# Score matmuls of the head-pair attention loop: high and low query halves stacked over the full 128-row contraction, with the operand layout, splits and counts around them

A Trainium2 kernel in raw Bass, reviewed for correctness before it was run.

## The reference

~~~python
import jax, jax.numpy as jnp
from jax import lax
import numpy as np
D_MODEL = 1024
BATCH = 1
SEQ = 512
DEPTH = 1
CHUNK = 64
Q_BLOCK = 128
N_BRANCH = 3
ATTN_HEADS = 8
ATTN_HEAD_DIM = 64
ATTN_WIDTH = ATTN_HEADS * ATTN_HEAD_DIM
POOL_WINDOWS = (2, 4, 8, 16)
POOL_GROUPS = 4
POOL_WIDTH = 512
POOL_GROUP_DIM = POOL_WIDTH // POOL_GROUPS
CONV_WIDTH = 512
CONV_K = 3
FFN_HIDDEN = -(-(8 * D_MODEL) // (3 * 256)) * 256
RMS_EPS = 1e-6
NEG_INF = -1e30
IN_SPLITS = (ATTN_WIDTH, ATTN_WIDTH, ATTN_WIDTH, ATTN_HEADS, POOL_WIDTH,
             CONV_WIDTH, CONV_WIDTH, CONV_WIDTH, N_BRANCH * D_MODEL)
IN_COLS = sum(IN_SPLITS)
IN_SPLIT_POINTS = tuple(int(p) for p in np.cumsum(IN_SPLITS)[:-1])
kernel_name = "hybrid_fox_pool_shortconv_gated_block"
def rms_norm(x, g):
    xf = x.astype(jnp.float32)
    y = xf * lax.rsqrt(jnp.mean(xf * xf, axis=-1, keepdims=True) + RMS_EPS)
    return (y * g.astype(jnp.float32)).astype(x.dtype)
def forgetting_attention(q, k, v, f_logit, b_f):
    B, S, H, Dh = q.shape
    log_f = jax.nn.log_sigmoid((f_logit + b_f).astype(jnp.float32))
    F = jnp.cumsum(log_f, axis=1)
    F_k = F.transpose(0, 2, 1)
    nblk = S // Q_BLOCK
    q_blocks = q.reshape(B, nblk, Q_BLOCK, H, Dh).swapaxes(0, 1)
    F_q_blocks = F.reshape(B, nblk, Q_BLOCK, H).swapaxes(0, 1)
    q_pos_blocks = jnp.arange(S, dtype=jnp.int32).reshape(nblk, Q_BLOCK)
    k_pos = jnp.arange(S, dtype=jnp.int32)
    scale = Dh ** -0.5
    def one_block(args):
        q_i, F_q_i, pos_i = args
        logits = jnp.einsum('bqhd,bkhd->bhqk', q_i, k).astype(jnp.float32) * scale
        decay = F_q_i.transpose(0, 2, 1)[..., :, None] - F_k[..., None, :]
        mask = k_pos[None, :] <= pos_i[:, None]
        logits = jnp.where(mask, logits + decay, NEG_INF)
        p = jax.nn.softmax(logits, axis=-1)
        return jnp.einsum('bhqk,bkhd->bqhd', p.astype(v.dtype), v)
    out = lax.map(one_block, (q_blocks, F_q_blocks, q_pos_blocks))
    return out.swapaxes(0, 1).reshape(B, S, H * Dh)
def multiscale_pool(u, pool_w, pool_scale):
    B, S, C = u.shape
    uf = u.astype(jnp.float32)
    c0 = jnp.pad(jnp.cumsum(uf, axis=1), ((0, 0), (1, 0), (0, 0)))
    n_avail = jnp.arange(1, S + 1, dtype=jnp.float32)[:, None]
    outs = []
    for g, w in enumerate(POOL_WINDOWS):
        sl = slice(g * POOL_GROUP_DIM, (g + 1) * POOL_GROUP_DIM)
        cg = c0[..., sl]
        lag = jnp.pad(cg, ((0, 0), (w, 0), (0, 0)))[:, :S + 1]
        mean = (cg - lag)[:, 1:] / jnp.minimum(n_avail, float(w))
        outs.append(mean - uf[..., sl])
    d = jnp.stack(outs, axis=2).astype(u.dtype)
    y = jnp.einsum('bsgc,gcd->bsgd', d, pool_w).reshape(B, S, C)
    return y * pool_scale
def short_gated_conv(v, gate_b, gate_c, conv_w):
    C = v.shape[-1]
    z = gate_c * v
    y = lax.conv_general_dilated(z, conv_w[:, None, :], window_strides=(1,),
                                 padding=[(CONV_K - 1, 0)],
                                 dimension_numbers=('NWC', 'WIO', 'NWC'),
                                 feature_group_count=C)
    return gate_b * y
def setup_inputs(seed: int = 0) -> dict:
    key = jax.random.key(seed)
    ks = jax.random.split(key, 18)
    f32 = jnp.float32
    def nrm(k, shape, fan_in):
        return jax.random.normal(k, shape, f32) * (fan_in ** -0.5)
    return {
        "x": jax.random.normal(ks[0], (BATCH, SEQ, D_MODEL), f32),
        "attn_norm": 1.0 + 0.05 * jax.random.normal(ks[1], (DEPTH, D_MODEL), f32),
        "w_in": nrm(ks[2], (DEPTH, D_MODEL, IN_COLS), D_MODEL),
        "b_forget": jax.random.uniform(ks[3], (DEPTH, ATTN_HEADS), f32, 1.0, 4.0),
        "b_gate": 0.1 * jax.random.normal(ks[4], (DEPTH, N_BRANCH * D_MODEL), f32),
        "w_proj_attn": nrm(ks[5], (DEPTH, ATTN_WIDTH, D_MODEL), ATTN_WIDTH),
        "pool_w": nrm(ks[6], (DEPTH, POOL_GROUPS, POOL_GROUP_DIM, POOL_GROUP_DIM), POOL_GROUP_DIM),
        "pool_scale": 1.0 + 0.1 * jax.random.normal(ks[7], (DEPTH, POOL_WIDTH), f32),
        "w_proj_pool": nrm(ks[8], (DEPTH, POOL_WIDTH, D_MODEL), POOL_WIDTH),
        "conv_w": nrm(ks[9], (DEPTH, CONV_K, CONV_WIDTH), CONV_K),
        "w_proj_conv": nrm(ks[10], (DEPTH, CONV_WIDTH, D_MODEL), CONV_WIDTH),
        "w_out": nrm(ks[11], (DEPTH, D_MODEL, D_MODEL), D_MODEL),
        "ffn_norm": 1.0 + 0.05 * jax.random.normal(ks[12], (DEPTH, D_MODEL), f32),
        "w_gate_up": nrm(ks[13], (DEPTH, D_MODEL, 2 * FFN_HIDDEN), D_MODEL),
        "w_down": nrm(ks[14], (DEPTH, FFN_HIDDEN, D_MODEL), FFN_HIDDEN),
        "final_norm": 1.0 + 0.05 * jax.random.normal(ks[15], (D_MODEL,), f32),
    }
def reference(x, attn_norm, w_in, b_forget, b_gate, w_proj_attn, pool_w, pool_scale,
              w_proj_pool, conv_w, w_proj_conv, w_out, ffn_norm, w_gate_up, w_down,
              final_norm):
    B, S, D = x.shape
    for l in range(DEPTH):
        h = rms_norm(x, attn_norm[l])
        proj = h @ w_in[l]
        q, k, v, f_logit, u, cv, cb, cc, g = jnp.split(proj, IN_SPLIT_POINTS, axis=-1)
        heads = (B, S, ATTN_HEADS, ATTN_HEAD_DIM)
        y_a = forgetting_attention(q.reshape(heads), k.reshape(heads), v.reshape(heads),
                                   f_logit, b_forget[l]) @ w_proj_attn[l]
        y_b = multiscale_pool(u, pool_w[l], pool_scale[l]) @ w_proj_pool[l]
        y_c = short_gated_conv(cv, cb, cc, conv_w[l]) @ w_proj_conv[l]
        gates = jax.nn.sigmoid(g + b_gate[l]).reshape(B, S, N_BRANCH, D)
        mixed = gates[..., 0, :] * y_a + gates[..., 1, :] * y_b + gates[..., 2, :] * y_c
        x = x + mixed @ w_out[l]
        h = rms_norm(x, ffn_norm[l])
        a, b = jnp.split(h @ w_gate_up[l], 2, axis=-1)
        x = x + (jax.nn.silu(a) * b) @ w_down[l]
    return rms_norm(x, final_norm)
_drawn_inputs = setup_inputs
def setup_inputs(seed=0):
    import zlib
    import numpy as np
    out = dict(_drawn_inputs(seed))
    spreads = {}
    factors = {}
    for name, (base, spread) in spreads.items():
        noise = np.random.default_rng([zlib.crc32(name.encode()), seed]).standard_normal(out[name].shape)
        drawn = base * np.exp(spread * noise) if base else spread * noise
        out[name] = __import__('jax').numpy.asarray(drawn.astype(out[name].dtype))
    for name, factor in factors.items():
        out[name] = (out[name] * factor).astype(out[name].dtype)
    return out
~~~

## The kernel before

This version passed the check below.

Parts that the change does not touch are left out, as marked.

~~~python
from contextlib import ExitStack
import concourse.bass as bass
from concourse import mybir
ALU = mybir.AluOpType
ACT = mybir.ActivationFunctionType
F32 = mybir.dt.float32
F32R = mybir.dt.float32r
I32 = mybir.dt.int32
AX_X = mybir.AxisListType.X
P = 128
SLOTS = 3
UB = 8
EPS = 1e-6
NEG_INF = -1e30
STAGES = [("norm", 1, 0), ("front", 1, 5), ("pair", 4, 6), ("mix", 4, 9), ("out", 1, 8),
          ("ffn_first", 1, 2), ("ffn", 7, 6), ("down_a", 3, 3), ("down_a_end", 1, 2),
          ("down_b", 3, 3), ("down_b_end", 1, 2)]
RAISED = {
    "free0": dict(norm=1, front=2, pair=2, mix=2, out=2, ffn_first=1, ffn=1, down_b_end=1),
    "free1": dict(norm=1, front=2, pair=2, mix=2, out=2, ffn_first=1, ffn=1, down_b_end=1),
    "free2": dict(norm=1, front=3, pair=2, mix=2, out=2, ffn=1, down_a_end=1),
    "free3": dict(norm=1, front=3, pair=5, mix=2, out=2, ffn=1, down_a_end=1),
    "free4": dict(norm=1, front=2, pair=4, mix=2, out=2, ffn=1, down_b_end=1),
    "free5": dict(norm=1, front=2, pair=4, mix=1, out=2, ffn=1, down_b_end=1),
    "free6": dict(norm=1, front=2, pair=4, mix=1, out=2, ffn_first=1, down_a_end=1),
    "free7": dict(norm=2, front=2, pair=2, out=2, down_a_end=1),
    "full0": dict(norm=1, out=2, down_b_end=1), "full1": dict(norm=1, out=2, down_b_end=1),
    "full2": dict(norm=1, front=2, out=2, down_a_end=1),
    "full3": dict(norm=1, front=3, pair=5, out=1),
    "full4": dict(norm=1, front=2, pair=4, out=2, down_b_end=1),
    "full5": dict(norm=1, front=2, pair=4, out=2, down_b_end=1),
    "full6": dict(norm=1, front=2, pair=4, out=2, ffn_first=1, down_a_end=1),
    "full7": dict(norm=2, front=2, pair=2, out=1, down_a_end=1),
    "op_hi": dict(norm=8, front=8, pair=14, mix=2, out=8, ffn_first=1, ffn=3),
    "op_lo": dict(front=4, pair=1, mix=2, ffn_first=1, ffn=3),
    "scalar_tile": dict(norm=12, front=2, out=8, ffn_first=3, ffn=3, down_a_end=4,
                        down_b_end=16),
    "vector_tile": dict(norm=8, front=2, pair=1, mix=2, ffn_first=3, ffn=3, down_b_end=16),
    "row_max": dict(pair=2), "exp_done": dict(pair=2), "probs": dict(pair=2),
    "vector_step": dict(norm=19, front=23, pair=15, mix=2, ffn_first=6, ffn=3, down_b_end=9),
}
def stage_of(name):
    first = 0
    for s, times, units in STAGES:
        if s == name:
            return first, units
        first += times * units
def count(what, stage, i, k):
    before = 0
    for s, times, _ in STAGES:
        if s == stage:
            return before + i * RAISED[what].get(s, 0) + k
        before += times * RAISED[what].get(s, 0)
def unit(stage, i, j):
    first, per = stage_of(stage)
    return first + j + i * per, (first + j) % SLOTS
def loads_before(stage, i, j):
    first, per = stage_of(stage)
    return (first + j) // SLOTS + 1 + i * (per // SLOTS)
def hybrid_block(nc, x, attn_norm, w_in, b_forget, b_gate, w_proj_attn, pool_w, pool_scale,
                 w_proj_pool, conv_w, w_proj_conv, w_out, ffn_norm, w_gate_up, w_down,
                 final_norm, out):
    x, out = x[0], out[0]
    S, D = x.shape
    H = b_forget.shape[1]
    AW = w_proj_attn.shape[1]
    HD = AW // H
    FH = w_down.shape[1]
    TB, DB, WB, FB = S // P, D // P, AW // P, FH // P
    POOL_WINDOWS = (2, 4, 8, 16)
    PAD = max(POOL_WINDOWS)
    SCALE = float(HD) ** -0.5
# ... lines 73 to 75 left out
    COL_Q, COL_K, COL_V, COL_F = 0, AW, 2 * AW, 3 * AW
    COL_U = COL_F + H
    COL_CV, COL_CB, COL_CC = COL_U + AW, COL_U + 2 * AW, COL_U + 3 * AW
    COL_G = COL_U + 4 * AW
    V_ATTN, V_FFN, V_GATE = 0, DB, 2 * DB
    V_SCALE = V_GATE + 3 * DB
    V_CONV = V_SCALE + WB
    N_VECS = V_CONV + conv_k * WB
    with ExitStack() as ctx:
        def sb(name, shape, dt=F32):
            return ctx.enter_context(nc.sbuf_tensor(name, shape, dt))
        def sem(name):
            return ctx.enter_context(nc.semaphore(name))
        operands = sb("operands", [P, (DB + FB) * 2 * S], F32R)
        raw = sb("raw", [P, SLOTS, UB * P])
        whi = sb("whi", [P, SLOTS, UB * P], F32R)
        wlo = sb("wlo", [P, SLOTS, UB * P], F32R)
        big_x = sb("big_x", [P, DB * S])
        big_y = sb("big_y", [P, DB * S])
        work = sb("work", [P, 3072])
        ident = sb("ident", [P, P])
        mask = sb("mask", [P, P])
        ones = sb("ones", [P, S])
        vecs = sb("vecs", [P, N_VECS])
        inv16 = sb("inv16", [P, 4, PAD])
        steps16 = sb("steps16", [P, PAD], I32)
        recip16 = sb("recip16", [P, PAD])
        edge = sb("edge", [P, PAD])
        f_rows = sb("f_rows", [P, TB, H])
        stat = sb("stat", [P, 64])
        bias_f = sb("bias_f", [H, 1])
        def opnd(at, blocks):
            return at, at + blocks * S
        H_HI, H_LO = opnd(0, DB)
        BR = [opnd(2 * DB * S + 2 * WB * S * b, WB) for b in range(3)]
        T0 = 2 * DB * S + 6 * WB * S
        Q_HI, Q_LO, K_HI, K_LO, V_HI, V_LO = [T0 + S * j for j in range(6)]
        PT_AT = [0, 4 * P, 7 * P, 9 * P]
        PT_COLS = 11 * P
        PT = [(T0 + 6 * S + 2 * PT_COLS * a, T0 + 6 * S + 2 * PT_COLS * a + PT_COLS)
              for a in range(2)]
        F_HI, F_LO, SEL = PT[0][0], PT[0][0] + S, PT[0][0] + 2 * S
        DF = [(PT[0][0] + S * j, PT[0][0] + S * (j + 1)) for j in (4, 6)]
        PW_HI, PW_LO = PT[0][0] + 8 * S, PT[0][0] + 9 * S
        MX_HI, MX_LO = opnd(T0, DB)
        HID_HI, HID_LO = opnd(2 * DB * S, FB)
        SQUARED, RSQRT = (1, 2, 5, 8), (4, 7, 10, 12)
        VARIANCE, H_ROWS = (1, 2, 4, 6), (3, 5, 7, 8)
        POOL_MAP = ((3, 1, 1), (2, 2, 1), (3, 3, 3), (2, 3, 2))
        def op(at, n=S, rows=slice(0, P)):
            return operands[rows, at:at + n]
        def pt_at(j):
            return PT_AT[j] + (P if j == TB - 1 else 0)
        def opd(at, index, n=S):
            return operands[:, bass.ds(at + index * S, n)]
        def wk(slot, n=S, rows=slice(0, P)):
            return work[rows, slot * S:slot * S + n]
        VT, CV, CB, CY = 0, 1, 2, 3
        GA, ACC, TMP = 0, 3, 4
        A1, SG, B1, HD_ = 0, 1, 2, 3
        JUNK_OUT, JUNK, FG = 5, 2, 4
        cum = work[:, 0:PAD + S]
        diff = work[:, PAD + S:PAD + 2 * S]
        fz = work[0:H, PAD + 2 * S:PAD + 3 * S]
        fe = work[0:H, PAD + 3 * S:PAD + 4 * S]
        fF = work[0:H, PAD + 4 * S:PAD + 5 * S]
        vec_rows = work[0:N_VECS, PAD + 5 * S:PAD + 5 * S + P]
        pw_raw = big_y[:, 0:4 * P]
        L_AT = [0, 3 * P, 6 * P, 9 * P]
        L_COLS = 13 * P
        RSTD, DIAG = big_y[:, 0:S], big_y[:, S:2 * S]
        HALF = D // 2
        DOWN_BANKS = ((6, 7, 2, 3), (4, 5, 0, 1))
        TAIL_TILES = [4 * t for t in range(TB)]
        SS_OUT, SS_DOWN = 48, 56
        def tok(buf, t, c):
            return buf[:, t * D + c * HALF:t * D + (c + 1) * HALF]
        final_g = work[:, FG * S:FG * S + D]
        banks = [ctx.enter_context(nc.psum_tensor(f"bank{b}", [P, S], F32)) for b in range(8)]
# ... lines 155 to 177 left out
        def wait_free(eng, b, stage, i, k):
            eng.wait_ge(free[b], count(f"free{b}", stage, i, k))
        block = ctx.enter_context(nc.Block())
        @block.sync
# ... lines 182 to 279 left out
        def _(pool):
            nc.gpsimd.memset(ident[:], 0.0).then_inc(consts, 1)
            nc.gpsimd.memset(mask[:], 0.0).then_inc(consts, 1)
            nc.gpsimd.memset(op(SEL, H * P, slice(0, H)).bitcast(F32), 0.0).then_inc(consts, 1)
            nc.gpsimd.memset(ones[:], 1.0).then_inc(consts, 1)
            pool.wait_ge(consts, 4)
# ... lines 286 to 298 left out
        def _(pe):
            def begin(b, stage, i, k):
                before = count(f"free{b}", stage, i, k - 1)
                if not (isinstance(before, int) and before == 0):
                    pe.wait_ge(free[b], before)
            def product(b, s, blocks, hi, lo, first, last, width=S, ready=None):
                for n, (wb, k) in enumerate(blocks):
                    if ready is not None:
# ... lines 307 to 316 left out
            def unit_ready(stage, i, j):
                n, s = unit(stage, i, j)
                pe.wait_ge(w_lo, n + 1)
                return s
            def whole(b, stage, i, j, k, hi, lo, ready=None):
                s = unit_ready(stage, i, j)
                begin(b, stage, i, k)
                mm = product(b, s, [(c, c) for c in range(UB)], hi, lo, True, True, ready=ready)
                mm.then_inc(used, 1)
            pe.wait_ge(const_in, 16 * 6)
            pe.wait_ge(consts, 8)
            nc.tensor.transpose(banks[7][:, 0:N_VECS], vec_rows, ident[0:N_VECS, 0:N_VECS]
                                ).then_inc(full[7], 1)
            for t in range(TB):
                pe.wait_ge(vector_tile, count("vector_tile", "norm", 0, H_ROWS[t]))
                for k in range(DB):
                    if t == 0 and k == 7:
# ... lines 334 to 338 left out
            def h_ready(k):
                wait_free(pe, k, "norm", 0, 1 if k < 7 else 2)
            def pool_map(g):
                pe.wait_ge(op_lo, count("op_lo", "front", 0, g + 1))
                if g == 0:
                    pe.wait_ge(pool_w_lo, 1)
                b, use, _ = POOL_MAP[g]
                begin(b, "front", 0, use)
# ... lines 347 to 358 left out
            whole(1, "front", 0, 4, 2, H_HI, H_LO)
            pe.wait_ge(vector_tile, count("vector_tile", "front", 0, 2))
            def spread_f(heads):
                for h in heads:
                    b = 4 + h % 4
                    begin(b, "front", 0, h // 4 + 1)
                    sel = op(SEL + h * P, P, slice(0, H))
                    nc.tensor.matmul(banks[b][:], sel, op(F_HI, S, slice(0, H)),
                                     start=True, stop=False)
                    nc.tensor.matmul(banks[b][:], sel, op(F_LO, S, slice(0, H)),
                                     start=False, stop=True).then_inc(full[b], 1)
            spread_f(range(4))
            begin(3, "front", 0, 2)
            for t in range(TB):
                tr = nc.tensor.transpose(banks[3][:, t * H:(t + 1) * H], fF[:, t * P:(t + 1) * P],
                                         ident[0:H, 0:H])
            tr.then_inc(full[3], 1)
            spread_f(range(4, H))
            pool_map(2)
            pool_map(3)
            with pe.Fori(0, WB) as i:
                whole(0, "pair", i, 0, 1, H_HI, H_LO)
                whole(1, "pair", i, 1, 1, H_HI, H_LO)
                s = unit_ready("pair", i, 2)
                begin(2, "pair", i, 1)
                product(2, s, [(c, c) for c in range(3)], H_HI, H_LO, True, False)
                wait_free(pe, 0, "pair", i, 1)
                wait_free(pe, 1, "pair", i, 1)
                for a in range(2):
                    rows = slice(a * HD, (a + 1) * HD)
                    for b in range(TB):
                        begin(3 + b, "pair", i, a + 1)
                        n = max(b + 1, 2) * P
                        dst = banks[3 + b][:, 0:n]
                        nc.tensor.matmul(dst, op(Q_HI + b * P, P, rows), op(K_HI, n, rows),
                                         start=True, stop=False)
                        nc.tensor.matmul(dst, op(Q_HI + b * P, P, rows), op(K_LO, n, rows),
                                         start=False, stop=False)
                        nc.tensor.matmul(dst, op(Q_LO + b * P, P, rows), op(K_HI, n, rows),
                                         start=False, stop=True).then_inc(full[3 + b], 1)
                product(2, s, [(c, c) for c in range(3, 8)], H_HI, H_LO, False, True
                        ).then_inc(used, 1)
                whole(0, "pair", i, 3, 2, H_HI, H_LO)
                wait_free(pe, 2, "pair", i, 1)
                begin(7, "pair", i, 1)
                for t in range(TB):
                    tr = nc.tensor.transpose(banks[7][:, t * P:(t + 1) * P],
                                             wk(VT)[:, t * P:(t + 1) * P], ident[:])
                tr.then_inc(full[7], 1)
                whole(1, "pair", i, 4, 2, H_HI, H_LO)
                def turn_probs(a):
                    pe.wait_ge(probs, count("probs", "pair", i, a + 1))
                    for j in range(TB):
                        begin(3 + j, "pair", i, 3 + a)
                        for b in range(j, TB):
                            at = a * L_COLS + L_AT[b] + j * P
                            tr = nc.tensor.transpose(banks[3 + j][:, b * P:(b + 1) * P],
                                                     big_y[:, at:at + P], ident[:])
                        tr.then_inc(full[3 + j], 1)
                turn_probs(0)
                s = unit_ready("pair", i, 5)
                begin(2, "pair", i, 2)
                product(2, s, [(c, c) for c in range(4)], H_HI, H_LO, True, False)
                turn_probs(1)
                product(2, s, [(c, c) for c in range(4, 8)], H_HI, H_LO, False, True
                        ).then_inc(used, 1)
                for a, b, k in ((0, 7, 2), (1, 3, 5)):
                    wait_free(pe, 7, "pair", i, 1)
                    for j in range(TB):
                        wait_free(pe, 3 + j, "pair", i, 3 + a)
                    begin(b, "pair", i, k)
                    for j in range(TB):
# ... lines 431 to 441 left out
            with pe.Fori(0, DB // 2) as i:
# ... lines 443 to 450 left out
                whole(1, "mix", i, 1, 1, H_HI, H_LO)
                wait_free(pe, 7, "pair", 3, 2)
                wait_free(pe, 3, "pair", 3, 5)
                project(2, [(0, 3, 1), (1, 4, 1)])
                whole(2, "mix", i, 3, 1, H_HI, H_LO)
                pe.wait_ge(op_lo, count("op_lo", "pair", 3, 1))
                project(4, [(2, 5, 1), (2, 6, 1)])
                whole(0, "mix", i, 5, 2, H_HI, H_LO)
# ... lines 459 to 473 left out
            def turn_x1(c):
                for t in range(TB):
                    wait_free(pe, 4 * c + t, "out", 0, 1)
                for m in range(4 * c, 4 * c + 4):
                    for t in range(TB):
# ... lines 479 to 482 left out
            for j in range(8):
                c, n = j // 4, j % 4
                s = unit_ready("out", 0, j)
                if j == 0:
                    pe.wait_ge(op_lo, count("op_lo", "mix", 3, 1))
                if j == 3:
                    pe.wait_ge(op_lo, count("op_lo", "mix", 3, 2))
                for t in range(TB):
                    if n == 0:
# ... lines 492 to 499 left out
            def x1_part(j, c):
# ... lines 501 to 504 left out
                def split(k):
                    wait_free(pe, k, "out", 0, 2)
                mm = product(j, s, [(k, k) for k in range(4 * c, 4 * c + 4)], H_HI, H_LO,
                             c == 0, c == 1, ready=split)
# ... lines 509 to 514 left out
            x1_part(1, 1)
            pe.wait_ge(vector_tile, count("vector_tile", "ffn_first", 0, 2))
            begin(6, "ffn_first", 0, 1)
            nc.tensor.matmul(banks[6][:], ones[:, 0:P], DIAG, start=True, stop=True
                             ).then_inc(full[6], 1)
            with pe.Fori(0, 7) as i:
                for j in range(3):
                    a = (2 * j + 2) % 6
                    whole(a, "ffn", i, 2 * j, 1, H_HI, H_LO)
                    whole(a + 1, "ffn", i, 2 * j + 1, 1, H_HI, H_LO)
            pe.wait_ge(op_lo, count("op_lo", "ffn", 6, 2))
            for c, part in enumerate("ab"):
                units = [(f"down_{part}", n // 3, n % 3) for n in range(9)]
# ... lines 528 to 530 left out
                for n, (stage, i, j) in enumerate(units[:apart]):
                    s = unit_ready(stage, i, j)
                    if n == 10:
                        pe.wait_ge(op_lo, count("op_lo", "ffn", 6, 3))
                    for t in range(TB):
                        b = DOWN_BANKS[c][t]
# ... lines 537 to 555 left out
        def _(act):
            def split_hi(stage, i, j):
# ... lines 558 to 561 left out
                nc.scalar.copy(whi[:, s, :], raw[:, s, :]).then_inc(w_hi, 1)
            def operand_hi(dst, src, scale=1.0):
                nc.scalar.activation(dst, src, ACT.Copy, scale=scale).then_inc(op_hi, 1)
            def tile(dst, src, func, **kw):
                return nc.scalar.activation(dst, src, func, **kw).then_inc(scalar_tile, 1)
            nc.scalar.preload_act_table_set("natural_log_exp_and_others")
            def square(t):
# ... lines 569 to 597 left out
            def diff_hi(g):
# ... lines 599 to 601 left out
                wait_free(act, (1, 2, 0, 1)[g], "front", 0, (1, 1, 2, 2)[g])
                operand_hi(op(DF[g % 2][0]), diff)
            def copy_f(heads):
                for h in heads:
                    b = 4 + h % 4
                    wait_full(act, b, "front", 0, h // 4 + 1)
                    nc.scalar.copy(big_x[:, h * S:(h + 1) * S], banks[b][:]).then_inc(free[b], 1)
            diff_hi(0)
            split_hi("front", 0, 4)
            pool_out(0)
            diff_hi(1)
            split_hi("front", 0, 5)
            pool_out(1)
            diff_hi(2)
            split_hi("front", 0, 6)
            copy_f(range(4))
            diff_hi(3)
            pool_out(2)
            copy_f(range(4, H))
            split_hi("front", 0, 7)
            pool_out(3)
            with act.Fori(0, WB) as i:
                wait_unit(act, "pair", i, 0)
                operand_hi(op(Q_HI), banks[0][:], SCALE)
                split_hi("pair", i, 3)
                wait_unit(act, "pair", i, 1)
                operand_hi(op(K_HI), banks[1][:])
                split_hi("pair", i, 4)
                for a in range(2):
                    act.wait_ge(row_max, count("row_max", "pair", i, a + 1))
                    for b in range(TB):
                        lg = big_y[:, a * L_COLS + L_AT[b]:a * L_COLS + L_AT[b] + (b + 1) * P]
                        at = 4 * a + b
                        e = nc.scalar.activation(lg, lg, ACT.Exp, bias=stat[:, 16 + at:17 + at],
                                                 accum_out=stat[:, 24 + at:25 + at])
                    e.then_inc(exp_done, 1)
                    if a == 0:
                        wait_unit(act, "pair", i, 2)
                        nc.scalar.copy(wk(VT), banks[2][:]).then_inc(free[2], 1)
                        split_hi("pair", i, 5)
                wait_unit(act, "pair", i, 3)
                nc.scalar.copy(wk(CV), banks[0][:]).then_inc(free[0], 1)
                wait_full(act, 7, "pair", i, 1)
                operand_hi(op(V_HI), banks[7][:])
                split_hi("pair", i, 6)
                wait_unit(act, "pair", i, 4)
                nc.scalar.copy(wk(CB), banks[1][:]).then_inc(free[1], 1)
                split_hi("pair", i, 7)
                for a in range(2):
                    for j in range(TB):
                        wait_full(act, 3 + j, "pair", i, 3 + a)
                        operand_hi(op(PT[a][0] + pt_at(j), S - j * P), banks[3 + j][:, j * P:S])
                for a, b, k in ((0, 7, 2), (1, 3, 5)):
                    rows = slice(a * HD, (a + 1) * HD)
# ... lines 656 to 661 left out
            with act.Fori(0, DB // 2) as i:
                def gate(j, b, k, br, mm):
# ... lines 664 to 668 left out
                    nc.scalar.activation(wk(GA + br), banks[b][:], ACT.Sigmoid,
                                         bias=vecs[:, bass.ds(i * 2 + (V_GATE + br * DB + mm), 1)]
                                         ).then_inc(free[b], 1)
                def merged_hi(mm):
                    act.wait_ge(vector_tile, count("vector_tile", "mix", i, mm + 1))
# ... lines 674 to 724 left out
            nc.scalar.preload_act_table_set("natural_log_exp_and_others")
            act.wait_ge(vector_tile, count("vector_tile", "ffn_first", 0, 1))
            tile(stat[:, 8:12], stat[:, 4:8], ACT.Ln)
            act.wait_ge(scalar_tile, count("scalar_tile", "ffn_first", 0, 1))
            tile(stat[:, 12:16], stat[:, 8:12], ACT.Exp, scale=-0.5)
            nc.scalar.preload_act_table(ACT.Sigmoid)
            wait_full(act, 6, "ffn_first", 0, 1)
            nc.scalar.copy(RSTD, banks[6][:]).then_inc(free[6], 1)
            hidden("ffn_first", 0, 0, 0)
            with act.Fori(0, 7) as i:
# ... lines 735 to 758 left out
        def _(dve):
# ... lines 760 to 764 left out
            def leave():
                want = RAISED["vector_step"].get(where["stage"], 0)
                assert where["steps"] == want, (where, want)
            def step(ins):
                where["steps"] += 1
                ins.then_inc(vector_step, 1)
                dve.wait_ge(vector_step, count("vector_step", where["stage"], where["i"],
                                               where["steps"]))
            def split_lo(stage, i, j):
                n, s = unit(stage, i, j)
                dve.wait_ge(w_hi, n + 1)
                nc.vector.tensor_tensor(wlo[:, s, :], raw[:, s, :], whi[:, s, :].bitcast(F32),
                                        ALU.subtract).then_inc(w_lo, 1)
            def operand_lo(stage, i, k, hi, lo, src, scale=None, bank=None):
                dve.wait_ge(op_hi, count("op_hi", stage, i, k))
                if scale is None:
                    ins = nc.vector.tensor_tensor(lo, src, hi.bitcast(F32), ALU.subtract)
                else:
                    ins = nc.vector.scalar_tensor_tensor(out=lo, in0=src, scalar=scale,
                                                         in1=hi.bitcast(F32), op0=ALU.mult,
                                                         op1=ALU.subtract)
                ins.then_inc(op_lo if bank is None else free[bank], 1)
            def newton(rstd, var, tmp, out):
                step(nc.vector.tensor_tensor(tmp, var, rstd, ALU.mult))
# ... lines 789 to 808 left out
            for t in range(TB):
                if t + 1 < TB:
                    mean_square(t + 1)
                if t == 1:
                    wait_full(dve, 7, "norm", 0, 1)
                    nc.vector.tensor_copy(vecs[:], banks[7][:, 0:N_VECS]).then_inc(free[7], 1)
                    wait_free(dve, 7, "norm", 0, 1)
                ss, var, tmp, rstd = [stat[:, c + t:c + t + 1] for c in (0, 4, 8, 12)]
# ... lines 817 to 819 left out
                nc.vector.tensor_scalar(big_y[:, t * D:(t + 1) * D], big_x[:, t * D:(t + 1) * D],
                                        ss, None, ALU.mult).then_inc(vector_tile, 1)
            split_lo("front", 0, 0)
            for k in range(DB):
# ... lines 824 to 829 left out
            nc.vector.tensor_scalar(fz, banks[0][0:H, :], bias_f[:, 0:1], None, ALU.add
                                    ).then_inc(free[0], 1)
            wait_free(dve, 0, "front", 0, 1)
            nc.vector.scalar_tensor_tensor(out=fe, in0=fz, scalar=-1.0, in1=fz, op0=ALU.mult,
                                           op1=ALU.max).then_inc(vector_tile, 1)
            def pool_diff(g, j, bank, k):
# ... lines 836 to 845 left out
                nc.vector.tensor_tensor(diff[:, 0:PAD], edge[:], banks[bank][:, 0:PAD],
                                        ALU.subtract).then_inc(free[bank], 1)
            def diff_lo(g, k):
                operand_lo("front", 0, k, op(DF[g % 2][0]), op(DF[g % 2][1]), diff)
# ... lines 850 to 877 left out
            dve.wait_ge(op_lo, 3)
            pool_diff(3, 4, 1, 2)
            wait_full(dve, 3, "front", 0, 2)
            nc.vector.tensor_copy(f_rows[:].rearrange("p t h -> p (t h)"), banks[3][:, 0:TB * H]
                                  ).then_inc(free[3], 1)
            diff_lo(3, 6)
            split_lo("front", 0, 6)
            pool_lo(2, 7)
            split_lo("front", 0, 7)
            pool_lo(3, 8)
            for b in range(4, 8):
                wait_full(dve, b, "front", 0, 2)
            for a in range(2):
                for half in PT[a]:
                    zeros = op(half + PT_AT[TB - 1], P).bitcast(F32)
                    step(nc.vector.memset(zeros, 0.0))
            with dve.Fori(0, WB) as i:
                enter("pair", i)
                operand_lo("pair", i, 1, op(Q_HI), op(Q_LO), banks[0][:], SCALE, 0)
                split_lo("pair", i, 3)
                operand_lo("pair", i, 2, op(K_HI), op(K_LO), banks[1][:], None, 1)
                split_lo("pair", i, 4)
                for b in range(3, 8):
                    wait_free(dve, b, "front", 0, RAISED[f"free{b}"]["front"])
                for a in range(2):
                    lg = big_y[:, a * L_COLS:(a + 1) * L_COLS]
                    for b in range(TB):
                        n = (b + 1) * P
                        wait_full(dve, 3 + b, "pair", i, a + 1)
                        nc.vector.scalar_tensor_tensor(
                            out=lg[:, L_AT[b]:L_AT[b] + n],
                            in0=big_x[:, bass.ds(i * (2 * S) + a * S, n)],
                            scalar=f_rows[:, b, bass.ds(i * 2 + a, 1)],
                            in1=banks[3 + b][:, 0:n], op0=ALU.add, op1=ALU.add
                            ).then_inc(free[3 + b], 1)
                    for b in range(TB):
                        wait_free(dve, 3 + b, "pair", i, a + 1)
                    diag = lg.rearrange("p (a c) -> p a c", c=P)[:, 0:13:4, :]
                    step(nc.vector.tensor_tensor(
                        diag, diag, mask[:].rearrange("p (a c) -> p a c", a=1)
                        .to_broadcast([P, TB, P]), ALU.add))
                    for b in range(TB):
                        step(nc.vector.tensor_reduce(
                            stat[:, 32 + 4 * a + b:33 + 4 * a + b],
                            lg[:, L_AT[b]:L_AT[b] + (b + 1) * P], AX_X, ALU.max))
                    nc.vector.tensor_scalar(stat[:, 16 + 4 * a:20 + 4 * a],
                                            stat[:, 32 + 4 * a:36 + 4 * a], -1.0, None, ALU.mult
                                            ).then_inc(row_max, 1)
                for a in range(2):
                    dve.wait_ge(exp_done, count("exp_done", "pair", i, a + 1))
                    step(nc.vector.reciprocal(stat[:, 40 + 4 * a:44 + 4 * a],
                                              stat[:, 24 + 4 * a:28 + 4 * a]))
                    for b in range(TB):
                        at = a * L_COLS + L_AT[b]
                        lg = big_y[:, at:at + (b + 1) * P]
                        ins = nc.vector.tensor_scalar(lg, lg, stat[:, 40 + 4 * a + b:41 + 4 * a + b],
                                                      None, ALU.mult)
                    ins.then_inc(probs, 1)
                split_lo("pair", i, 5)
                operand_lo("pair", i, 3, op(V_HI), op(V_LO), banks[7][:], None, 7)
                split_lo("pair", i, 6)
                split_lo("pair", i, 7)
                for a in range(2):
                    for j in range(TB):
                        operand_lo("pair", i, 4 + 4 * a + j,
                                   op(PT[a][0] + pt_at(j), S - j * P),
                                   op(PT[a][1] + pt_at(j), S - j * P),
                                   banks[3 + j][:, j * P:S], None, 3 + j)
                wait_unit(dve, "pair", i, 5)
                wait_free(dve, 0, "pair", i, 2)
                nc.vector.tensor_tensor(wk(CV), banks[2][:], wk(CV), ALU.mult
                                        ).then_inc(free[2], 1)
                wait_free(dve, 2, "pair", i, 2)
                for a, b in ((0, 7), (1, 3)):
                    rows = slice(a * HD, (a + 1) * HD)
                    operand_lo("pair", i, 12 + a, operands[rows, bass.ds(BR[0][0] + i * S, S)],
                               operands[rows, bass.ds(BR[0][1] + i * S, S)], banks[b][rows, :],
                               None, b)
                def tap(k):
                    return vecs[:, bass.ds(i + (V_CONV + k * WB), 1)]
                dve.wait_ge(op_lo, count("op_lo", "pair", i, 0))
                step(nc.vector.tensor_scalar(wk(CY), wk(CV), tap(2), None, ALU.mult))
                for k in (1, 0):
                    lag = 2 - k
                    step(nc.vector.scalar_tensor_tensor(
                        out=wk(CY)[:, lag:S], in0=wk(CV)[:, 0:S - lag], scalar=tap(k),
                        in1=wk(CY)[:, lag:S], op0=ALU.mult, op1=ALU.add))
                wait_free(dve, 1, "pair", i, 2)
                nc.vector.tensor_tensor(wk(CY), wk(CY), wk(CB), ALU.mult
                                        ).then_inc(vector_tile, 1)
                operand_lo("pair", i, 14, opd(BR[2][0], i), opd(BR[2][1], i), wk(CY))
                split_lo("pair", i, 8)
            with dve.Fori(0, DB // 2) as i:
                enter("mix", i)
                def gated(dst, j, b, k, br, mm):
                    wait_unit(dve, "mix", i, j)
                    wait_free(dve, br, "mix", i, 1 + mm)
                    nc.vector.tensor_tensor(dst, banks[b][:], wk(GA + br), ALU.mult
                                            ).then_inc(free[b], 1)
                    return lambda: wait_free(dve, b, "mix", i, k)
                for mm in range(2):
                    split_lo("mix", i, 3 + 5 * mm)
                    split_lo("mix", i, 4 + 5 * mm)
                    dve.wait_ge(op_lo, count("op_lo", "mix", i, mm))
                    first = gated(wk(ACC), 2 + 5 * mm, 3, 1 + mm, 0, mm)
                    second = gated(wk(TMP), 2 + 5 * mm, 4, 1 + mm, 1, mm)
                    first()
                    second()
                    step(nc.vector.tensor_tensor(wk(ACC), wk(ACC), wk(TMP), ALU.add))
                    split_lo("mix", i, 5 + 5 * mm)
                    if mm == 0:
                        split_lo("mix", i, 6)
                    gated(wk(TMP), 4, 5 + mm, 1, 2, mm)()
                    nc.vector.tensor_tensor(wk(ACC), wk(ACC), wk(TMP), ALU.add
                                            ).then_inc(vector_tile, 1)
                    operand_lo("mix", i, 1 + mm, opd(MX_HI, i * 2 + mm), opd(MX_LO, i * 2 + mm),
                               wk(ACC))
                    split_lo("mix", i, 7 if mm == 0 else 11)
            def residual(stage, c, b, t, other):
                nc.vector.tensor_tensor(tok(big_x, t, c), banks[b][:], tok(other, t, c), ALU.add
                                        ).then_inc(free[b], 1)
            def x1_half(c):
                for t in range(TB):
# ... lines 1001 to 1028 left out
            nc.vector.tensor_scalar(stat[:, 4:8], stat[:, 0:4], 1.0 / D, EPS, ALU.mult, ALU.add
                                    ).then_inc(vector_tile, 1)
            dve.wait_ge(vector_tile, count("vector_tile", "ffn_first", 0, 1))
            dve.wait_ge(scalar_tile, count("scalar_tile", "ffn_first", 0, 2))
            step(newton(stat[:, 12:16], stat[:, 4:8], stat[:, 8:12], stat[:, 0:4]))
            for t in range(TB):
                ins = nc.vector.tensor_scalar(DIAG[:, t * P:(t + 1) * P], ident[:],
                                              stat[:, t:t + 1], None, ALU.mult)
            ins.then_inc(vector_tile, 1)
            wait_free(dve, 6, "ffn_first", 0, 1)
            def hidden(stage, i, j, a):
                wait_unit(dve, stage, i, 2 * j)
                nc.vector.tensor_tensor(wk(A1), banks[a][:], RSTD, ALU.mult).then_inc(free[a], 1)
                split_lo(stage, i, 2 * j + 3)
                wait_unit(dve, stage, i, 2 * j + 1)
                nc.vector.tensor_tensor(wk(B1), banks[a + 1][:], RSTD, ALU.mult
                                        ).then_inc(free[a + 1], 1)
                wait_free(dve, a, stage, i, 1)
                dve.wait_ge(scalar_tile, count("scalar_tile", stage, i,
# ... lines 1048 to 1109 left out
_INS = ["x", "attn_norm", "w_in", "b_forget", "b_gate", "w_proj_attn", "pool_w", "pool_scale",
        "w_proj_pool", "conv_w", "w_proj_conv", "w_out", "ffn_norm", "w_gate_up", "w_down",
        "final_norm"]
def kernel(**inputs):
# ... lines 1114 to 1119 left out
    for name in _INS:
        a = _np.ascontiguousarray(inputs[name])
        arrays[f"in_{name}_dram"] = a
        args.append(nc.dram_tensor(f"in_{name}_dram", a.shape, _mybir.dt.from_np(a.dtype),
                                   kind="ExternalInput").ap())
    shape = inputs["x"].shape
    args.append(nc.dram_tensor("out_0_dram", shape, F32, kind="ExternalOutput").ap())
# ... lines 1127 to 1130 left out
~~~

## The change

Each head has 64 dimensions, so the three score products per tile, high·high, high·low and low·high, used only half of the array's rows. The change stores, for each head, the high part of Q in its own 64 partitions and the low part in the other 64 (`QS[a]`), and the high part of K in both halves (`KK[a]`). One 128-row matmul then gives high·high plus low·high, and a 64-row matmul adds high·low, so two matmuls replace three. ScalarE makes the extra cross-half K copies and signals them with one more `op_hi` increment, which TensorE waits for while VectorE already computes the low part of K.

~~~diff
--- before.py
+++ after.py
@@ -30,9 +30,9 @@
     "full4": dict(norm=1, front=2, pair=4, out=2, down_b_end=1),
     "full5": dict(norm=1, front=2, pair=4, out=2, down_b_end=1),
     "full6": dict(norm=1, front=2, pair=4, out=2, ffn_first=1, down_a_end=1),
     "full7": dict(norm=2, front=2, pair=2, out=1, down_a_end=1),
-    "op_hi": dict(norm=8, front=8, pair=14, mix=2, out=8, ffn_first=1, ffn=3),
+    "op_hi": dict(norm=8, front=8, pair=15, mix=2, out=8, ffn_first=1, ffn=3),
     "op_lo": dict(front=4, pair=1, mix=2, ffn_first=1, ffn=3),
     "scalar_tile": dict(norm=12, front=2, out=8, ffn_first=3, ffn=3, down_a_end=4,
                         down_b_end=16),
     "vector_tile": dict(norm=8, front=2, pair=1, mix=2, ffn_first=3, ffn=3, down_b_end=16),
@@ -108,12 +108,13 @@
             return at, at + blocks * S
         H_HI, H_LO = opnd(0, DB)
         BR = [opnd(2 * DB * S + 2 * WB * S * b, WB) for b in range(3)]
         T0 = 2 * DB * S + 6 * WB * S
-        Q_HI, Q_LO, K_HI, K_LO, V_HI, V_LO = [T0 + S * j for j in range(6)]
+        QS, KK = [T0, T0 + S], [T0 + 2 * S, T0 + 3 * S]
+        K_LO, V_HI, V_LO = [T0 + S * j for j in (4, 5, 6)]
         PT_AT = [0, 4 * P, 7 * P, 9 * P]
         PT_COLS = 11 * P
-        PT = [(T0 + 6 * S + 2 * PT_COLS * a, T0 + 6 * S + 2 * PT_COLS * a + PT_COLS)
+        PT = [(T0 + 7 * S + 2 * PT_COLS * a, T0 + 7 * S + 2 * PT_COLS * a + PT_COLS)
               for a in range(2)]
         F_HI, F_LO, SEL = PT[0][0], PT[0][0] + S, PT[0][0] + 2 * S
         DF = [(PT[0][0] + S * j, PT[0][0] + S * (j + 1)) for j in (4, 6)]
         PW_HI, PW_LO = PT[0][0] + 8 * S, PT[0][0] + 9 * S
@@ -123,8 +124,10 @@
         VARIANCE, H_ROWS = (1, 2, 4, 6), (3, 5, 7, 8)
         POOL_MAP = ((3, 1, 1), (2, 2, 1), (3, 3, 3), (2, 3, 2))
         def op(at, n=S, rows=slice(0, P)):
             return operands[rows, at:at + n]
+        def half_rows(a):
+            return slice(a * HD, (a + 1) * HD)
         def pt_at(j):
             return PT_AT[j] + (P if j == TB - 1 else 0)
         def opd(at, index, n=S):
             return operands[:, bass.ds(at + index * S, n)]
@@ -383,19 +386,18 @@
                 begin(2, "pair", i, 1)
                 product(2, s, [(c, c) for c in range(3)], H_HI, H_LO, True, False)
                 wait_free(pe, 0, "pair", i, 1)
                 wait_free(pe, 1, "pair", i, 1)
+                pe.wait_ge(op_hi, count("op_hi", "pair", i, 3))
                 for a in range(2):
-                    rows = slice(a * HD, (a + 1) * HD)
+                    rows = half_rows(a)
                     for b in range(TB):
                         begin(3 + b, "pair", i, a + 1)
                         n = max(b + 1, 2) * P
                         dst = banks[3 + b][:, 0:n]
-                        nc.tensor.matmul(dst, op(Q_HI + b * P, P, rows), op(K_HI, n, rows),
+                        nc.tensor.matmul(dst, op(QS[a] + b * P, P), op(KK[a], n),
                                          start=True, stop=False)
-                        nc.tensor.matmul(dst, op(Q_HI + b * P, P, rows), op(K_LO, n, rows),
-                                         start=False, stop=False)
-                        nc.tensor.matmul(dst, op(Q_LO + b * P, P, rows), op(K_HI, n, rows),
+                        nc.tensor.matmul(dst, op(QS[a] + b * P, P, rows), op(K_LO, n, rows),
                                          start=False, stop=True).then_inc(full[3 + b], 1)
                 product(2, s, [(c, c) for c in range(3, 8)], H_HI, H_LO, False, True
                         ).then_inc(used, 1)
                 whole(0, "pair", i, 3, 2, H_HI, H_LO)
@@ -621,12 +623,20 @@
             split_hi("front", 0, 7)
             pool_out(3)
             with act.Fori(0, WB) as i:
                 wait_unit(act, "pair", i, 0)
-                operand_hi(op(Q_HI), banks[0][:], SCALE)
+                for a in range(2):
+                    rows = half_rows(a)
+                    ins = nc.scalar.activation(op(QS[a], S, rows), banks[0][rows, :], ACT.Copy,
+                                               scale=SCALE)
+                ins.then_inc(op_hi, 1)
                 split_hi("pair", i, 3)
                 wait_unit(act, "pair", i, 1)
-                operand_hi(op(K_HI), banks[1][:])
+                for other in (0, 1):
+                    for a in range(2):
+                        ins = nc.scalar.activation(op(KK[a], S, half_rows(a ^ other)),
+                                                   banks[1][half_rows(a), :], ACT.Copy)
+                    ins.then_inc(op_hi, 1)
                 split_hi("pair", i, 4)
                 for a in range(2):
                     act.wait_ge(row_max, count("row_max", "pair", i, a + 1))
                     for b in range(TB):
@@ -892,11 +902,22 @@
                     zeros = op(half + PT_AT[TB - 1], P).bitcast(F32)
                     step(nc.vector.memset(zeros, 0.0))
             with dve.Fori(0, WB) as i:
                 enter("pair", i)
-                operand_lo("pair", i, 1, op(Q_HI), op(Q_LO), banks[0][:], SCALE, 0)
+                dve.wait_ge(op_hi, count("op_hi", "pair", i, 1))
+                for a in range(2):
+                    rows = half_rows(a)
+                    ins = nc.vector.scalar_tensor_tensor(
+                        out=op(QS[a], S, half_rows(1 - a)), in0=banks[0][rows, :], scalar=SCALE,
+                        in1=op(QS[a], S, rows).bitcast(F32), op0=ALU.mult, op1=ALU.subtract)
+                ins.then_inc(free[0], 1)
                 split_lo("pair", i, 3)
-                operand_lo("pair", i, 2, op(K_HI), op(K_LO), banks[1][:], None, 1)
+                dve.wait_ge(op_hi, count("op_hi", "pair", i, 2))
+                for a in range(2):
+                    rows = half_rows(a)
+                    ins = nc.vector.tensor_tensor(op(K_LO, S, rows), banks[1][rows, :],
+                                                  op(KK[a], S, rows).bitcast(F32), ALU.subtract)
+                ins.then_inc(free[1], 1)
                 split_lo("pair", i, 4)
                 for b in range(3, 8):
                     wait_free(dve, b, "front", 0, RAISED[f"free{b}"]["front"])
                 for a in range(2):
@@ -933,14 +954,14 @@
                         ins = nc.vector.tensor_scalar(lg, lg, stat[:, 40 + 4 * a + b:41 + 4 * a + b],
                                                       None, ALU.mult)
                     ins.then_inc(probs, 1)
                 split_lo("pair", i, 5)
-                operand_lo("pair", i, 3, op(V_HI), op(V_LO), banks[7][:], None, 7)
+                operand_lo("pair", i, 4, op(V_HI), op(V_LO), banks[7][:], None, 7)
                 split_lo("pair", i, 6)
                 split_lo("pair", i, 7)
                 for a in range(2):
                     for j in range(TB):
-                        operand_lo("pair", i, 4 + 4 * a + j,
+                        operand_lo("pair", i, 5 + 4 * a + j,
                                    op(PT[a][0] + pt_at(j), S - j * P),
                                    op(PT[a][1] + pt_at(j), S - j * P),
                                    banks[3 + j][:, j * P:S], None, 3 + j)
                 wait_unit(dve, "pair", i, 5)
@@ -949,9 +970,9 @@
                                         ).then_inc(free[2], 1)
                 wait_free(dve, 2, "pair", i, 2)
                 for a, b in ((0, 7), (1, 3)):
                     rows = slice(a * HD, (a + 1) * HD)
-                    operand_lo("pair", i, 12 + a, operands[rows, bass.ds(BR[0][0] + i * S, S)],
+                    operand_lo("pair", i, 13 + a, operands[rows, bass.ds(BR[0][0] + i * S, S)],
                                operands[rows, bass.ds(BR[0][1] + i * S, S)], banks[b][rows, :],
                                None, b)
                 def tap(k):
                     return vecs[:, bass.ds(i + (V_CONV + k * WB), 1)]
@@ -964,9 +985,9 @@
                         in1=wk(CY)[:, lag:S], op0=ALU.mult, op1=ALU.add))
                 wait_free(dve, 1, "pair", i, 2)
                 nc.vector.tensor_tensor(wk(CY), wk(CY), wk(CB), ALU.mult
                                         ).then_inc(vector_tile, 1)
-                operand_lo("pair", i, 14, opd(BR[2][0], i), opd(BR[2][1], i), wk(CY))
+                operand_lo("pair", i, 15, opd(BR[2][0], i), opd(BR[2][1], i), wk(CY))
                 split_lo("pair", i, 8)
             with dve.Fori(0, DB // 2) as i:
                 enter("mix", i)
                 def gated(dst, j, b, k, br, mm):
~~~

## The check

The check is the build for the chip, then a run in the instruction-level simulator with its race detector on. The run must end, and the outputs must be finite and agree with the reference within bounds. The ways it can end:

A. it passes
B. a data race: two accesses to the same memory (SBUF, PSUM or DRAM) that nothing orders, a PSUM bank conflict among them
C. a semaphore race: a wait that different increments can meet, or an increment or clear that is not ordered with a wait and can change what the wait sees
D. deadlock or hang: instructions wait on each other for ever, whether the build finds the cycle, the simulator stops, or the run times out
E. NaN or inf turns up in an output or on the way
F. wrong values: finite, but they differ from the reference by more than the check allows
G. a read of memory that was never written or still holds another tile's data, or an access out of bounds
H. the build refuses the kernel: no space, an operand or instruction that the hardware rules do not allow, or a check of the builder such as low-precision accumulation
I. the chip stops the program with an error

## The review, before the run

**PSUM bank 1, the K projection (least trust).** ScalarE now reads it in two rounds, `for other in (0, 1)`, with `ins.then_inc(op_hi, 1)` at the end of each round. In a pair trip the first round raises `op_hi` to 2 and the second to 3.

VectorE waits only for `count("op_hi", "pair", i, 2)`. It then reads `banks[1][rows, :]` for both halves to form `K_LO`. Nothing orders these reads against ScalarE's second round, which reads `banks[1][half_rows(a), :]` over the same partitions.

The time overlap is real. Each ScalarE copy of 512 columns takes about 0.6 µs, so round two lasts about 1.2 µs after `op_hi` reaches 2. VectorE comes out of `split_lo("pair", i, 3)`, about 1.2 µs long, at roughly that moment, or is already waiting. Its two subtracts take about 0.65 µs each.

No bytes are corrupted in the ordinary sense, since both sides only read. However, the Trainium skill's PSUM page says that ScalarE and VectorE must not be on one bank and quadrant at once, read against read included. The old code had a single K copy, and VectorE waited for it, so the two engines never shared the bank. Waiting for 3 instead of 2 on VectorE would close this.

**Bank 1 against the next PE write.** For the K projection `free[1]` is raised by VectorE alone and does not cover ScalarE's second round. The new `pe.wait_ge(op_hi, count("op_hi", "pair", i, 3))` stands before the scores, hence before `whole(1, "pair", i, 4, 2, ...)`. Safe.

**Bank 0, the Q projection.** ScalarE reads both halves and raises `op_hi` once. VectorE waits for 1, and ScalarE does not return to bank 0 until unit 3. Safe.

**QS and KK across trips.** ScalarE rewrites them after `wait_unit(act, "pair", i, 0)` and `wait_unit(act, "pair", i, 1)`. PE reaches those products only after the previous trip's scores. VectorE's earlier reads are covered by `free[0]` and `free[1]`, which PE waited for. Within a trip, VectorE reads `QS[a]` in `half_rows(a)` and writes `half_rows(1 - a)`; the two heads use disjoint columns. ScalarE's cross copies write the half of `KK[a]` that VectorE does not read. Safe.

**Counts.** `op_hi` per trip is Q 1, K 2, V 1, probabilities 8, attention output 2, conv 1, which makes 15 and matches `pair=15`. The VectorE indices move to 4, 5 to 12, 13 to 14, and 15. Only ScalarE raises `op_hi`, in order. With 16 before the loop, PE waits for 19, 34, 49, 64. The replaced `operand_lo` calls took no `step`, so the `vector_step` assertion still holds.

**Deadlock.** ScalarE passes from the first K round to the second without a wait, so PE's new wait adds no cycle.

**Space.** T0 is 20480. Seven blocks of 512 and 5632 columns of `PT` end at 29696. The front stage's `PW_LO` ends at 29184 and `MX_LO` at 28672. All fit in 30720. Front-stage overlaps move together with `PT[0][0]`.

**Shapes and engine rules.** Inputs and outputs start at partition 0 or 64, with 64 partitions each. The VectorE instructions take one PSUM and one SBUF input on the same start partition; only the output moves to the other half for Q. All matmul operands are written as F32R.

**Algebra.** `QS[a]` against `KK[a]` gives Qhi·Khi + Qlo·Khi, and the 64-row matmul adds Qhi·Klo. `start` and `stop` flags are right, and every column read has been written.

The remaining uncertainty is whether the race detector counts two concurrent PSUM reads by different engines as a bank conflict. The visible part of the passing kernel shows no such pair, so it gives no evidence that they are tolerated.

Chances: A 0.33, B 0.57, C 0.02, D 0.02, E 0.01, F 0.02, G 0.01, H 0.02, I 0.00.

Forecast: B

## The result

The version failed with a data race.

~~~text
PsumBankConflict: PSUM bank conflict (core 0): DVE READ(bank1) and the earlier Activation READ(bank1) both use PSUM bank 1, partitions 0-31, and nothing orders them: the earlier instruction is Activation instruction #53 and engine DVE is only synchronized with Activation instructions through #52. Two engines may not access one 2048-byte PSUM bank within the same 32-partition quadrant at the same time, reads included and whether or not their bytes overlap (here partitions 0-63 on Activation and 0-63 on DVE): the bank is one single-ported RAM per partition and the hardware does not arbitrate. On trn2 the NEFF runs to completion and NRT reports TRAINIUM_NC_ERROR_TYPE_PSUM_COLLISION (NRT_EXEC_COMPLETED_WITH_ERR, code 1004), a colliding read can return corrupted data and a colliding Activation or DVE write is mostly dropped; measured for every pairing of a PE write, an Activation read or write and a DVE read or write in one block, clean across quadrants and across banks. Order the two with a semaphore wait, or put them on different banks. (neuron-cc's scheduler fences such pairs, in a pass concourse does not run; Tile serializes the accesses to each PSUM bank.)
Prior Instruction I-2654 : ACT Activation out=[dt.float32r@operands_set+1987584:[[30720, 64], [1, 512]]] in=[dt.float32@bank1_set:[[512, 64], [1, 512]], 0, 1, 0] func=ActivationFunctionType.Copy 
Current Instruction I-3442 : DVE TensorTensor wait:S[op_hi]>=R[DVE_tmp_3439] out=[dt.float32r@operands_set+22528:[[30720, 64], [1, 512]]] in=[dt.float32@bank1_set:[[512, 64], [1, 512]], dt.float32@operands_set+21504:[[30720, 64], [1, 512]]] op=AluOpType.subtract 
~~~

## The repair

A later version passed the same check. Against the failing version:

~~~diff
--- before.py
+++ after.py
@@ -625,23 +625,27 @@
             with act.Fori(0, WB) as i:
                 wait_unit(act, "pair", i, 0)
                 for a in range(2):
                     rows = half_rows(a)
                     ins = nc.scalar.activation(op(QS[a], S, rows), banks[0][rows, :], ACT.Copy,
                                                scale=SCALE)
                 ins.then_inc(op_hi, 1)
                 split_hi("pair", i, 3)
                 wait_unit(act, "pair", i, 1)
-                for other in (0, 1):
-                    for a in range(2):
-                        ins = nc.scalar.activation(op(KK[a], S, half_rows(a ^ other)),
-                                                   banks[1][half_rows(a), :], ACT.Copy)
-                    ins.then_inc(op_hi, 1)
+                for a in range(2):
+                    ins = nc.scalar.activation(op(KK[a], S, half_rows(a)),
+                                               banks[1][half_rows(a), :], ACT.Copy)
+                ins.then_inc(op_hi, 1)
+                act.wait_ge(op_hi, count("op_hi", "pair", i, 2))
+                for a in range(2):
+                    ins = nc.scalar.copy(op(KK[a], S, half_rows(1 - a)),
+                                         op(KK[a], S, half_rows(a)).bitcast(F32))
+                ins.then_inc(op_hi, 1)
                 split_hi("pair", i, 4)
                 for a in range(2):
                     act.wait_ge(row_max, count("row_max", "pair", i, a + 1))
                     for b in range(TB):
                         lg = big_y[:, a * L_COLS + L_AT[b]:a * L_COLS + L_AT[b] + (b + 1) * P]
                         at = 4 * a + b
                         e = nc.scalar.activation(lg, lg, ACT.Exp, bias=stat[:, 16 + at:17 + at],
                                                  accum_out=stat[:, 24 + at:25 + at])
                     e.then_inc(exp_done, 1)
~~~

## Why

The fault lies in which engines read PSUM bank 1, the K projection, and in how far VectorE waits before its own reads.

ScalarE reads the bank in two rounds:

`for other in (0, 1):`
`    for a in range(2):`
`        ins = nc.scalar.activation(op(KK[a], S, half_rows(a ^ other)), banks[1][half_rows(a), :], ACT.Copy)`
`    ins.then_inc(op_hi, 1)`

Round `other = 0` fills the home half of each `KK[a]`. Round `other = 1` reads the same bank rows again for the opposite half. Counting within one trip, the Q copies raise `op_hi` to 1, round 0 to 2 and round 1 to 3.

VectorE waits with `dve.wait_ge(op_hi, count("op_hi", "pair", i, 2))`. It then reads `banks[1][rows, :]` to form `K_LO`. The value 2 covers round 0 only. Nothing orders round 1 against VectorE, and ScalarE enters round 1 without a wait.

The message fits these lines. With T0 = 20480, `KK[0]` is at T0 + 2·512 = 21504 and `K_LO` at T0 + 4·512 = 22528. The ScalarE output offset 1987584 equals 64·30720 + 21504. That is `KK[0]` at partition 64, with input from bank 1 starting at partition 0: the instruction `other = 1, a = 0`.

The VectorE instruction writes offset 22528 and reads offset 21504, so it is the `a = 0` subtract, and it carries the `op_hi` wait. In code order the instruction before the reported ScalarE copy is `other = 0, a = 1`, which carries round 0's increment. This agrees with the message that VectorE "is only synchronized with Activation instructions through #52" while the conflict is with #53. Both touch partitions 0-63 of bank 1.

The new PE wait on `op_hi` count 3 does not help. It holds TensorE back, not VectorE.

In the repair, the deciding line is the new source of the cross copy: `op(KK[a], S, half_rows(a)).bitcast(F32)` in place of `banks[1][half_rows(a), :]`. ScalarE's last read of bank 1 in this phase is now in round 0, and VectorE's unchanged wait for 2 covers that. `free[1]`, which VectorE raises after that wait, again implies that both engines have finished with the bank.

ScalarE and VectorE may now both read the home half of `KK[a]` in SBUF, where the bank rule does not apply. The copied values are the ones round 0 already rounded, so both halves of `KK[a]` hold the same high part. This is a cure: the bank no longer has two unordered readers.

The added `act.wait_ge(op_hi, count("op_hi", "pair", i, 2))` is a consequence of the new source. ScalarE now reads in SBUF what its own preceding instructions wrote, and that read-after-write needs a wait. The wait does not bear on the bank. Splitting the loop in two and calling `nc.scalar.copy` are only form. The count of 15, PE's wait for 3 and VectorE's shifted indices stay as they were, and since this diff alone made the check pass, the check accepts them.

Making VectorE wait for 3 instead of 2 would also order the two, at the cost of a later `K_LO` (not run). The evidence does not settle how long the reads would overlap in time. The message states a missing order, not a measured overlap.

## On a chip

Yes, if the two reads overlap in time: the Trainium skill's page "PSUM — Partial Sum Buffer" says that the hardware does not arbitrate two engines on one bank and quadrant, reads against reads included, that the run then ends with status 1004, and that colliding reads mostly return wrong data. ScalarE enters its second round with no wait while VectorE is released, so an overlap is likely by the code, but no chip run is shown.

## The review in hindsight

The forecast and the cause were right. The deciding step was to split the single `op_hi` count into its rounds: "VectorE waits only for `count("op_hi", "pair", i, 2)`", while the second round still reads the same partitions of bank 1 and raises 3. The review also saw that PE's new wait protects the next write to the bank, which `free[1]` alone would not.

One sentence is flawed: "No bytes are corrupted in the ordinary sense, since both sides only read." The PSUM page it relied on says that colliding readers mostly get wrong data, so the harm on a chip is in the values and not only in the status. The doubt left open at the end, whether the race detector counts two reads as a conflict, is answered by the message: "reads included and whether or not their bytes overlap".

The fix it named, VectorE waiting for 3, would close the gap (not run). The repair that passed moved the second round's source out of PSUM instead.

## What to carry to other kernels

When one read of a PSUM bank is split into several instructions with an increment after each group, recheck every other engine that touches the bank: unless the later groups wait for that engine, its wait must cover the last access to a 32-partition quadrant that both touch, not the first group that supplies its data. Two readers on different engines need an order in PSUM just as a reader and a writer do, by bank and 32-partition quadrant. Where a second copy of the same data is needed, taking it from the SBUF copy keeps that second read off the bank, but the engine must then wait for its own earlier write.
